# A change to a kernel

A Trainium2 kernel in raw Bass. Each change is traced through the code before it is run; then its result is given, and at the end why.

## The inputs

From the reference program:

~~~python
D_MODEL = 1024
BATCH = 1
SEQ = 256
DEPTH = 2
CHUNK = 64
Q_BLOCK = 128
D_MIX = D_MODEL
D_FF = 2816
CONV_K = 4
EPS = 1e-6
ROPE_THETA = 10000.0
GDN_HEADS = 4
GDN_DK = 64
GDN_DV = 64
GDN_QK_W = GDN_HEADS * GDN_DK
GDN_W = GDN_HEADS * GDN_DV
DIFF_HEADS = 4
DIFF_DH = 32
DIFF_DV = 2 * DIFF_DH
DIFF_QK_W = 2 * DIFF_HEADS * DIFF_DH
DIFF_W = DIFF_HEADS * DIFF_DV
SSD_HEADS = 4
SSD_P = 64
SSD_N = 128
SSD_G = 2
SSD_W = SSD_HEADS * SSD_P
MLSTM_HEADS = 4
MLSTM_DH = 64
MLSTM_W = MLSTM_HEADS * MLSTM_DH
IN_SPLITS = (GDN_QK_W, GDN_QK_W, GDN_W, GDN_W, GDN_HEADS, GDN_HEADS,
             DIFF_QK_W, DIFF_QK_W, DIFF_W,
             SSD_W, SSD_W + 2 * SSD_G * SSD_N, SSD_HEADS,
             MLSTM_W, MLSTM_W, MLSTM_W, MLSTM_W, MLSTM_HEADS, MLSTM_HEADS)
IN_COLS = sum(IN_SPLITS)
_first_inputs = first_inputs
_narrow_inputs = first_inputs
HEAD_DIM = 64
RET_HEADS = 4
RET_DK = 64
RET_DV = 128
DIL_HEADS = 4
SB_HEADS = 4
IN_WIDTH = sum(IN_SIZES)
BLOCK = 128
def setup_inputs(seed=0):
    out = dict(first_inputs(seed))
    for name, value in second_inputs(seed + 1).items():
        if name != "x":
            out[name + "_2"] = value
    return out
def setup_inputs(seed=0):
    import zlib
    import numpy as np
    out = dict(_drawn_inputs(seed))
    spreads = {}
    factors = {'b_ada_2': 2.992}
    for name, (base, spread) in spreads.items():
        noise = np.random.default_rng([zlib.crc32(name.encode()), seed]).standard_normal(out[name].shape)
        drawn = base * np.exp(spread * noise) if base else spread * noise
        out[name] = jnp.asarray(drawn.astype(out[name].dtype))
    for name, factor in factors.items():
        out[name] = (out[name] * factor).astype(out[name].dtype)
    return out
~~~

## The kernel

This version passes the check below. Parts that the changes do not touch are left out, as marked.

~~~python
from contextlib import ExitStack
import numpy as np
import concourse.bass as bass
from concourse import mybir
F32 = mybir.dt.float32
F32R = mybir.dt.float32r
BF16 = mybir.dt.bfloat16
ALU = mybir.AluOpType
ACT = mybir.ActivationFunctionType
AX = mybir.AxisListType.X
P = 128
SEQ = 256
TILES = SEQ // P
D = 1024
KT = D // P
# ... lines 16 to 50 left out
FEATURE1 = (0, 1, 3, 6, 7, 8, 10, 11)
MIX1, MIX2 = (IN1 + WO) // SLOTS, (IN2 + WO) // SLOTS
C_IDENT, C_TRIU, C_ONES, C_SU, C_BLOCK = 0, 128, 256, 384, 512
C_MT = 640
C_NEGM = C_MT + 7 * 128
C_NEGD = C_NEGM + 128
C_SGN = C_NEGD + 384
C_ROPE = C_SGN + 12
N1 = C_ROPE + 64
C2_SL, C2_NEGC, C2_CNT, C2_RET, C2_ROT = 0, 128, 512, 896, 896 + 4 * 384
N2 = C2_ROT + 2 * 2 * 2 * 32
NBASE = C_BLOCK
R_SPB, R_ALOG, R_IB, R_DSK, R_LAM, R_LI, R_GAIN = 0, 12, 24, 28, 32, 160, 162
NR = R_GAIN + D
F_CONV, F_CB = 0, 48
NFP = 54
ARENA = 23376
class Steps:
    def __init__(self, sem, names):
        self.sem, self.names, self.turn = sem, names.split(), 0
        assert len(set(self.names)) == len(self.names)
    def at(self, name, use):
        return use * len(self.names) + (self.names.index(name) + 1)
    def done(self, name):
        assert self.names[self.turn] == name, (self.names[self.turn], name)
        self.turn = (self.turn + 1) % len(self.names)
        return self.sem
def over(ap, shape, *dims):
    for d in dims:
        ap = ap.unsqueeze(d)
    return ap.to_broadcast(shape)
def build(nc, t, out):
    ctx = ExitStack()
    def sb(name, shape, dt=F32):
        return ctx.enter_context(nc.sbuf_tensor(name, shape, dt))
    def sem(name):
        return ctx.enter_context(nc.semaphore(name))
    def steps(name, names):
        return Steps(sem(name), names)
    ps = ctx.enter_context(nc.psum_tensor("ps", [P, 8, 512], F32))
    x = sb("x", [P, TILES, D])
    tok = sb("tok", [P, TILES, D])
    hT = sb("hT", [P, 2, KT, SEQ], F32R)
    hT_hi, hT_lo = hT[:, 0, :, :], hT[:, 1, :, :]
    raw = sb("raw", [P, SLOTS, KT * FB])
    w_hi = sb("w_hi", [P, UBUF, UNIT], F32R)
    w_lo = sb("w_lo", [P, UBUF, UNIT], F32R)
    hidden = sb("hidden", [P, 2, 2 * SEQ])
    silu_g, act = hidden[:, 0, :], hidden[:, 1, :]
    act_hi = sb("act_hi", [P, FB // P, SEQ], F32R)
    act_lo = sb("act_lo", [P, FB // P, SEQ], F32R)
    entry_hi = sb("entry_hi", [P, UNIT], F32R)
    rows = sb("rows", [P, 2, D])
    arena_at = nc.sbuf_base
    arena = sb("arena", [P, ARENA])
    exit_hi, entry_lo, exit_lo = (nc.alloc_sbuf_tensor_at(name, [P, UNIT], F32R, offset=arena_at + 4 * at) for name, at in (
        ("exit_hi", EXIT_HI), ("entry_lo", ENTRY_LO), ("exit_lo", EXIT_LO)))
    base = sb("base", [P, NBASE])
    stat = sb("stat", [P, 8])
    stats, mean_var = sb("stats", [P, 9]), sb("mean_var", [P, 2])
    IDENT, TRIU = base[:, C_IDENT:C_IDENT + P], base[:, C_TRIU:C_TRIU + P]
    ONES, SU = base[:, C_ONES:C_ONES + P], base[:, C_SU:C_SU + P]
    TU = base[:, C_TRIU:C_TRIU + SEQ]
    x_first, x_ready = sem("x_first"), sem("x_ready")
    base_in = sem("base_in")
    settled = sem("settled")
    rows_in = sem("rows_in")
    raw_in = [sem(f"raw_in{i}") for i in range(SLOTS)]
    unit_first = sem("unit_first")
    unit_hi, unit_lo = sem("unit_hi"), sem("unit_lo")
    unit_done = sem("unit_done")
    silu_done, act_ready = sem("silu_done"), sem("act_ready")
    gate_part, gate_sum = sem("gate_part"), sem("gate_sum")
    up_part, up_sum = sem("up_part"), sem("up_sum")
    act_split, act_rest = sem("act_split"), sem("act_rest")
    proj_evac = sem("proj_evac")
    pre_t = steps("pre_t", "trans0a trans0b trans1a trans1b")
    pre_a, pre_ra = steps("pre_a", "hi0a hi0b hi1a hi1b"), steps("pre_ra", "ssq0 root0 ssq1a part1 ssq1b root1")
    pre_v, pre_rv = steps("pre_v", "lo0a lo1a lo0b lo1b"), steps("pre_rv", "rstd0 tok0a tok0b rstd1 tok1a tok1b")
    acc_half, acc_bank = sem("acc_half"), sem("acc_bank")
# ... lines 131 to 137 stand in the diff
    resid = steps("resid", "gained0 added0 gained1 added1")
    out_v = steps("out_v", "gained0 added0 gained1 added1")
    mod_p = steps("mod_p", "biased scale gain bias shift")
    def settle(eng):
        eng.sem_inc(settled, 1)
    def acc(tile):
        return ps[:, 2 * tile:2 * tile + 2, :]
    def ring(w, B, j):
        return w[:, (B + (j[1] if isinstance(j, tuple) else j)) % UBUF, :]
    def is_first(j):
        return not isinstance(j, tuple) and j == 0
    def is_last(B, j):
        return not isinstance(j, tuple) and B + j == LAST[B]
    def hi_of(B, j):
        return entry_hi[:] if is_first(j) else exit_hi[:] if is_last(B, j) else ring(w_hi, B, j)
    def lo_of(B, j):
        return entry_lo[:] if is_first(j) else exit_lo[:] if is_last(B, j) else ring(w_lo, B, j)
    def hi_unit(a, B, j, slot, loads, half, width=UNIT):
        if B == j == 0:
            a.wait_ge(unit_first, 16)
        elif half == 0 or B == 0 and j == 1:
            a.wait_ge(raw_in[slot], loads * 16)
        if not is_first(j) and not is_last(B, j):
            a.wait_ge(unit_done, B + (j - UBUF + 1 + CREDIT if not isinstance(j, tuple) else j[0] + (j[1] - UBUF + 1 + CREDIT)))
        nc.scalar.activation(hi_of(B, j)[:, 0:width], raw[:, slot, half * UNIT:half * UNIT + width],
                             ACT.Copy).then_inc(unit_hi, 1)
    def lo_unit(v, B, j, slot, half, width=UNIT):
        v.wait_ge(unit_hi, B + (j + 1 if not isinstance(j, tuple) else j[0] + (j[1] + 1)))
        nc.vector.tensor_tensor(lo_of(B, j)[:, 0:width], raw[:, slot, half * UNIT:half * UNIT + width],
                                hi_of(B, j)[:, 0:width].bitcast(F32), ALU.subtract).then_inc(unit_lo, 1)
    def first_hi(a, B, loads):
        hi_unit(a, B, 0, 0, loads[0] + 1, 0)
    def first_lo(v, B):
        lo_unit(v, B, 0, 0, 0)
    def unit_ready(pe, which, B, j):
        n = 1 + (CREDIT if which is unit_lo else 0)
        pe.wait_ge(which, B + (j + n if not isinstance(j, tuple) else j[0] + (j[1] + n)))
    def feature_unit(pe, B, j, bank, half):
        h_, l_ = (w.rearrange("p (k n) -> p k n", k=4) for w in (hi_of(B, j), lo_of(B, j)))
        unit_ready(pe, unit_hi, B, j)
        for s in range(2):
            o, c = ps[:, bank, s * SEQ:(s + 1) * SEQ], slice(s * P, (s + 1) * P)
            for k in range(4):
                nc.tensor.matmul(o, h_[:, k, c], hT_hi[:, 4 * half + k, :], start=(half == s == k == 0), stop=False)
                nc.tensor.matmul(o, h_[:, k, c], hT_lo[:, 4 * half + k, :], start=False, stop=False)
        unit_ready(pe, unit_lo, B, j)
        for s in range(2):
            o, c = ps[:, bank, s * SEQ:(s + 1) * SEQ], slice(s * P, (s + 1) * P)
            for k in range(4):
                last = nc.tensor.matmul(o, l_[:, k, c], hT_hi[:, 4 * half + k, :], start=False,
                                        stop=(half == s == 1 and k == 3))
        last.then_inc(unit_done, 1)
    def wide_unit(pe, B, j, bank, half):
        h_, l_ = (w.rearrange("p (k n) -> p k n", k=4) for w in (hi_of(B, j), lo_of(B, j)))
        def both_ends(stop):
            for s in range(2):
                o, c = ps[:, bank + s, :].rearrange("p (z t) -> p z t", z=2), slice(s * P, (s + 1) * P)
                for k in range(4):
                    last = nc.tensor.matmul(o, h_[:, k, c], hT[:, :, 4 * half + k, :], start=(half == k == 0),
                                            stop=stop and k == 3)
            return last
        def low_weights():
            for s in range(2):
                c = slice(s * P, (s + 1) * P)
                for k in range(4):
                    last = nc.tensor.matmul(ps[:, bank + s, 0:SEQ], l_[:, k, c], hT_hi[:, 4 * half + k, :], start=False,
                                            stop=False)
            return last
        if half == 0:
            unit_ready(pe, unit_hi, B, j)
            both_ends(False)
            unit_ready(pe, unit_lo, B, j)
            low_weights().then_inc(unit_done, 1)
        else:
            unit_ready(pe, unit_lo, B, j)
            low_weights()
            both_ends(True).then_inc(unit_done, 1)
    def entry_pair(pe, B, g, banks, place):
        def products(j, w, z, end, start=False, stop=False):
            w = w(B, j).rearrange("p (k n) -> p k n", k=4)
# ... lines 218 to 248 left out
    def token_unit(pe, B, j, bank, half, width=FB, chunks=4):
        h_, l_ = (w[:, 0:chunks * width].rearrange("p (k n) -> p k n", k=chunks) for w in (hi_of(B, j), lo_of(B, j)))
        end = half == 1 or chunks == KT
        unit_ready(pe, unit_hi, B, j)
        for tile in range(TILES):
            o, c = ps[:, bank, tile * width:(tile + 1) * width], slice(tile * P, (tile + 1) * P)
            for k in range(chunks):
# ... lines 256 to 258 left out
        for tile in range(TILES):
            o, c = ps[:, bank, tile * width:(tile + 1) * width], slice(tile * P, (tile + 1) * P)
            for k in range(chunks):
                last = nc.tensor.matmul(o, hT_hi[:, 4 * half + k, c], l_[:, k, :], start=False,
                                        stop=(end and tile == 1 and k == chunks - 1))
# ... lines 264 to 379 left out
        def split_act(n, done, home=act_hi):
# ... lines 381 to 465 left out
    def transposes_pe(tile):
        for k in range(KT):
            c = (k % 2) * SEQ + tile * P
            last = nc.tensor.transpose(ps[:, 4 + k // 2, c:c + P], tok[:, tile, k * P:(k + 1) * P], IDENT)
# ... lines 470 to 478 left out
    def split_wait(pe, g, part, name):
        S, use = ({"hi": pre_a, "lo": pre_v}[part], g) if g < 6 else ({"hi": pre2_a, "lo": pre2_v}[part], g - 6)
        pe.wait_ge(S.sem, S.at(part + name, use))
# ... lines 482 to 490 left out
        return acc(tile).rearrange("p b (k t) -> p b k t", k=4)
    def tile_of(w, tile):
        return w[:, :, tile * P:(tile + 1) * P].rearrange("p (b k) t -> p b k t", b=2)
    def x_wait(eng, g, tile, bank=1):
        if g == tile == 0:
            eng.wait_ge(x_first, 16)
        else:
            eng.wait_ge(x_ready, g * 16 + (8 if tile == 0 else 12 + 4 * bank) if g else 16)
    def keep(n):
        for _ in range(n):
            nc.tensor.matmul(ps[:, 5, :], IDENT.bitcast(BF16)[:, 0:P], TU.bitcast(BF16), start=True, stop=True)
    TOKEN_BANKS = (("0a", 0, 0), ("0b", 0, 1), ("1a", 1, 0), ("1b", 1, 1))
    FIRST_BANKS = (TOKEN_BANKS[0], TOKEN_BANKS[2], TOKEN_BANKS[1], TOKEN_BANKS[3])
    def pre_pe(pe, g):
        if g:
            keep(9)
            pe.wait_ge(post_v.sem, post_v.at("gained1b", g - 1))
            keep(4)
            pe.wait_ge(x_ready, g * 16 + 16)
            keep(2)
        for name, tile, bank in TOKEN_BANKS:
            pe.wait_ge(pre_rv.sem, pre_rv.at(f"tok{name}", g))
            for k in range(4):
                last = nc.tensor.transpose(tile_bank(tile)[:, bank, k, :],
                                           tok[:, tile, (4 * bank + k) * P:(4 * bank + k + 1) * P], IDENT)
            last.then_inc(pre_t.done(f"trans{name}"), 1)
            if g and name == "0b":
                keep(1)
        if g:
            keep(1)
    def pre_hi(a, g):
        for name, tile, bank in TOKEN_BANKS:
            a.wait_ge(pre_t.sem, pre_t.at(f"trans{name}", g))
            nc.scalar.activation(tile_of(hT_hi, tile)[:, bank], tile_bank(tile)[:, bank], ACT.Copy).then_inc(
                pre_a.done(f"hi{name}"), 1)
    def pre_lo(v, g):
        for name, tile, bank in FIRST_BANKS:
            v.wait_ge(pre_a.sem, pre_a.at(f"hi{name}", g))
            nc.vector.tensor_tensor(tile_of(hT_lo, tile)[:, bank], tile_bank(tile)[:, bank],
                                    tile_of(hT_hi, tile)[:, bank].bitcast(F32), ALU.subtract).then_inc(
                                        pre_v.done(f"lo{name}"), 1)
    def pre_act(a, g, between=None):
        def after(name):
            a.wait_ge(pre_ra.sem, pre_ra.at(name, g))
        if g == 0:
            nc.scalar.activation(stat[:, 7:8], one[:], ACT.Sqrt)
        x_wait(a, g, 0)
        nc.scalar.activation(hidden[:].rearrange("p a b -> p (a b)"), x[:, 0, :], ACT.Square,
                             accum_out=stat[:, 2:3]).then_inc(pre_ra.done("ssq0"), 1)
        after("ssq0")
        nc.scalar.activation(stat[:, 2:3], stat[:, 2:3], ACT.Sqrt, scale=1.0 / D,
                             bias=eps[:, 0:1]).then_inc(pre_ra.done("root0"), 1)
        x_wait(a, g, 1, 0)
        nc.scalar.activation(hidden[:, 0, :], x[:, 1, 0:512], ACT.Square,
                             accum_out=stat[:, 3:4]).then_inc(pre_ra.done("ssq1a"), 1)
        after("ssq1a")
        nc.scalar.activation(stat[:, 3:4], stat[:, 3:4], ACT.Identity, scale=1.0 / D,
                             bias=eps[:, 0:1]).then_inc(pre_ra.done("part1"), 1)
        x_wait(a, g, 1)
        nc.scalar.activation(hidden[:, 1, :], x[:, 1, 512:D], ACT.Square,
                             accum_out=stat[:, 6:7]).then_inc(pre_ra.done("ssq1b"), 1)
        after("ssq1b")
        nc.scalar.activation(stat[:, 3:4], stat[:, 6:7], ACT.Sqrt, scale=1.0 / D,
                             bias=stat[:, 3:4]).then_inc(pre_ra.done("root1"), 1)
        if between:
            between()
        pre_hi(a, g)
    def pre_dve(v, g):
        v.wait_ge(rows_in, g * 16 + 16)
        for name, tile, bank in TOKEN_BANKS:
            rstd, c = stat[:, 2 + tile:3 + tile], slice(bank * 512, (bank + 1) * 512)
            if bank == 0:
                x_wait(v, g, tile)
                v.wait_ge(pre_ra.sem, pre_ra.at(f"root{tile}", g))
                nc.vector.reciprocal(rstd, rstd).then_inc(pre_rv.done(f"rstd{tile}"), 1)
                v.wait_ge(pre_rv.sem, pre_rv.at(f"rstd{tile}", g))
            nc.vector.scalar_tensor_tensor(tok[:, tile, c], x[:, tile, c], rstd, rows[:, 1, c], ALU.mult,
                                           ALU.mult).then_inc(pre_rv.done(f"tok{name}"), 1)
        pre_lo(v, g)
    def turned(tile):
        return tok[:, tile, :].rearrange("p (b k t) -> p b k t", b=2, k=4)
    def pre2_pe(pe, g):
        h = g - 6
        keep(3)
        if h:
            gate_pe(pe, h)
        for name, tile, bank in TOKEN_BANKS:
            pe.wait_ge(x_ready, g * 16 + (8, 8, 12, 16)[2 * tile + bank])
            for k in range(4):
                last = nc.tensor.transpose(tile_bank(tile)[:, bank, k, :], x[:, tile, (4 * bank + k) * P:(4 * bank + k + 1) * P],
                                           IDENT)
            last.then_inc(pre2_t.done(f"trans{name}"), 1)
            if name == "0b" and h:
                keep(3)
            elif name == "0b":
                gate_pe(pe, h)
# ... lines 587 to 594 stand in the diff
        h = g - 6
# ... lines 596 to 619 stand in the diff
                                    tile_of(hT_hi, tile)[:, bank].bitcast(F32), ALU.subtract).then_inc(
                                        pre2_v.done(f"lo{name}"), 1)
    def post_act(a, g, which, weight, ready):
        def after(name):
            a.wait_ge(post_a.sem, post_a.at(name, g))
        nc.scalar.activation(stat[:, 7:8], one[:], ACT.Sqrt).then_inc(post_a.done("table"), 1)
        for tile, come in enumerate(((acc_half, g + 1), (post_v.sem, post_v.at("gained1a", g)))):
            a_, b_ = stat[:, tile:tile + 1], stat[:, 4 + tile:5 + tile]
            a.wait_ge(*come)
            nc.scalar.activation(hidden[:, 0, :], acc(tile)[:, 0, :], ACT.Square,
                                 accum_out=a_).then_inc(post_a.done(f"ssq{tile}a"), 1)
            after(f"ssq{tile}a")
            nc.scalar.activation(a_, a_, ACT.Identity, scale=1.0 / (D * weight ** 2),
                                 bias=eps[:, which:which + 1]).then_inc(post_a.done(f"part{tile}"), 1)
            if tile == 0:
                a.wait_ge(post_v.sem, post_v.at("gained0b", g))
            else:
                a.wait_ge(*ready)
            nc.scalar.activation(hidden[:, 1, :], acc(tile)[:, 1, :], ACT.Square,
                                 accum_out=b_).then_inc(post_a.done(f"ssq{tile}b"), 1)
            after(f"ssq{tile}b")
            nc.scalar.activation(a_, b_, ACT.Sqrt, scale=1.0 / (D * weight ** 2), bias=a_).then_inc(
                post_a.done(f"root{tile}"), 1)
    def post_dve(v, g):
        def weighed(tile, bank):
            c = slice(bank * 512, (bank + 1) * 512)
            nc.vector.tensor_tensor(tok[:, tile, c], acc(tile)[:, bank, :], rows[:, 0, c], ALU.mult).then_inc(
                post_v.done(f"gained{tile}{'ab'[bank]}"), 1)
        def added(tile, c, n):
            nc.vector.scalar_tensor_tensor(x[:, tile, c], tok[:, tile, c], stat[:, tile:tile + 1], x[:, tile, c],
                                           ALU.mult, ALU.add).then_inc(x_ready, n)
        def rooted(tile):
            v.wait_ge(post_a.sem, post_a.at(f"root{tile}", g))
            nc.vector.reciprocal(stat[:, tile:tile + 1], stat[:, tile:tile + 1]).then_inc(post_v.done(f"rstd{tile}"), 1)
            v.wait_ge(post_v.sem, post_v.at(f"rstd{tile}", g))
        v.wait_ge(rows_in, g * 16 + 32)
        v.wait_ge(acc_half, g + 1)
        weighed(0, 1)
        v.wait_ge(post_a.sem, post_a.at("ssq0a", g))
        weighed(0, 0)
        v.wait_ge(acc_bank, g + 1)
        weighed(1, 0)
        rooted(0)
        added(0, slice(0, D), 8)
        v.wait_ge(post_a.sem, post_a.at("ssq1b", g))
        weighed(1, 1)
        rooted(1)
        for i in range(2):
            added(1, slice(i * 512, (i + 1) * 512), 4)
    def ln_act(a, h):
        nc.scalar.activation(stat[:, 7:8], one[:], ACT.Sqrt).then_inc(ln_a.done("table"), 1)
        a.wait_ge(ln_v.sem, ln_v.at("neg0", h))
        nc.scalar.activation(hidden[:].rearrange("p a b -> p (a b)"), tok[:, 0, :], ACT.Square,
                             bias=stat[:, 0:1], accum_out=stat[:, 2:3]).then_inc(ln_a.done("ssq0"), 1)
        a.wait_ge(ln_a.sem, ln_a.at("ssq0", h))
        nc.scalar.activation(stat[:, 2:3], stat[:, 2:3], ACT.Sqrt, scale=1.0 / D,
                             bias=eps[:, 2:3]).then_inc(ln_a.done("root0"), 1)
        a.wait_ge(ln_v.sem, ln_v.at("bias0", h))
        nc.scalar.activation(x[:, 0, :], tok[:, 0, :], ACT.Identity, scale=stat[:, 2:3], bias=stat[:, 0:1]).then_inc(x_ready, 8)
        nc.scalar.activation(hidden[:, 0, :], tok[:, 1, 0:512], ACT.Square, scale=-1.0, bias=stats[:, 1:2],
                             accum_out=stats[:, 2:3]).then_inc(ln_a.done("ssq1a"), 1)
    def ln_root(a, h):
        a.wait_ge(ln_v.sem, ln_v.at("mean1", h))
        nc.scalar.activation(stat[:, 3:4], mean_var[:, 1:2], ACT.Sqrt, bias=eps[:, 2:3]).then_inc(ln_a.done("root1"), 1)
    def ln_dve(v, h, ready):
        two = "p (b n) -> p b n"
        def after(name):
            v.wait_ge(ln_v.sem, ln_v.at(name, h))
        def bank(i, out=None):
            c, b = slice(i * 512, (i + 1) * 512), "ab"[i]
            nc.vector.tensor_tensor(tok[:, 1, c], acc(1)[:, i, :], gate_row[:, c], ALU.mult).then_inc(
                ln_v.done(f"gated1{b}"), 1)
            after(f"gated1{b}")
            nc.vector.scalar_tensor_tensor(tok[:, 1, c], x[:, 1, c], ALPHA, tok[:, 1, c], ALU.mult, ALU.add,
                                           accum_out=out).then_inc(ln_v.done(f"mixed1{b}"), 1)
            after(f"mixed1{b}")
        def rooted(tile):
            v.wait_ge(ln_a.sem, ln_a.at(f"root{tile}", h))
            nc.vector.reciprocal(stat[:, 2 + tile:3 + tile], stat[:, 2 + tile:3 + tile]).then_inc(ln_v.done(f"rstd{tile}"), 1)
            after(f"rstd{tile}")
        v.wait_ge(gate_a, h + 1)
        v.wait_ge(acc_half, h + 7)
        nc.vector.tensor_tensor(tok[:, 0, :].rearrange(two, b=2), acc(0), gate_row.rearrange(two, b=2),
                                ALU.mult).then_inc(ln_v.done("gated0"), 1)
        after("gated0")
        nc.vector.scalar_tensor_tensor(tok[:, 0, :], x[:, 0, :], ALPHA, tok[:, 0, :], ALU.mult, ALU.add,
                                       accum_out=stat[:, 0:1]).then_inc(ln_v.done("mixed0"), 1)
        after("mixed0")
        nc.vector.tensor_scalar(stat[:, 0:1], stat[:, 0:1], -1.0 / D, None, ALU.mult).then_inc(ln_v.done("neg0"), 1)
        v.wait_ge(acc_bank, h + 7)
        bank(0, stat[:, 4:5])
        nc.vector.tensor_scalar(stats[:, 1:2], stat[:, 4:5], 1.0 / 512, None, ALU.mult).then_inc(ln_v.done("mean1a"), 1)
        rooted(0)
        nc.vector.tensor_tensor(stat[:, 0:1], stat[:, 0:1], stat[:, 2:3], ALU.mult).then_inc(ln_v.done("bias0"), 1)
        v.wait_ge(*ready)
        bank(1)
        nc.vector.bn_stats(stats[:, 3:9], tok[:, 1, 512:D]).then_inc(ln_v.done("stats1b"), 1)
        v.wait_ge(one_set, 6)
        v.wait_ge(ln_a.sem, ln_a.at("ssq1a", h))
        after("stats1b")
        nc.vector.bn_aggr(mean_var[:], stats[:]).then_inc(ln_v.done("mean1"), 1)
        if h < GROUPS - 1:
            rooted(1)
            for i in range(2):
                c = slice(i * 512, (i + 1) * 512)
                nc.vector.tensor_scalar(x[:, 1, c], tok[:, 1, c], mean_var[:, 0:1], stat[:, 3:4], ALU.subtract,
                                        ALU.mult).then_inc(x_ready, 4)
            return
        v.wait_ge(rows_in, 12 * 16 + 16)
        v.wait_ge(x_ready, 12 * 16 + 8)
        affine(v, out_v, 0, 0, 0)
        affine(v, out_v, 0, 0, 1)
        after("mean1")
        nc.vector.scalar_tensor_tensor(x[:, 1, :], tok[:, 1, :], mean_var[:, 0:1], rows[:, 0, :], ALU.subtract,
                                       ALU.mult).then_inc(out_v.done("gained1"), 1)
        rooted(1)
        v.wait_ge(out_v.sem, out_v.at("gained1", 0))
        nc.vector.scalar_tensor_tensor(x[:, 1, :], x[:, 1, :], stat[:, 3:4], rows[:, 1, :], ALU.mult,
                                       ALU.add).then_inc(out_v.done("added1"), 1)
    def affine(v, S, use, tile, which):
        if which == 0:
            nc.vector.tensor_tensor(x[:, tile, :], x[:, tile, :], rows[:, 0, :], ALU.mult).then_inc(S.done(f"gained{tile}"), 1)
        else:
            v.wait_ge(S.sem, S.at(f"gained{tile}", use))
            nc.vector.tensor_tensor(x[:, tile, :], x[:, tile, :], rows[:, 1, :], ALU.add).then_inc(S.done(f"added{tile}"), 1)
    def resid_dve(v, g, tile, which):
        if tile == which == 0:
            v.wait_ge(rows_in, g * 16 + 16)
        affine(v, resid, g - 7, tile, which)
    def mixer_load(sp, B, ends, n, src, width=KT * FB):
        sp.wait_ge(unit_lo, B + (CREDIT + (ends[n - SLOTS] if n >= SLOTS else (-6, -4, -2, 0)[n])))
        sp.dma_start(raw[:, n % SLOTS, 0:width], src).then_inc(raw_in[n % SLOTS], 16)
    def mixer_units(ends, n):
        first = ends[n - 1] if n else 0
        return [(j, j - first) for j in range(first, ends[n])]
    def mixer_hi(a, B, ends, n, loads):
        for j, half in mixer_units(ends, n):
            width = UNIT if ends[n] - (ends[n - 1] if n else 0) == 2 else KT * SMALL
            hi_unit(a, B, j, n % SLOTS, loads[n % SLOTS] + (n // SLOTS + 1), half, width)
    def mixer_lo(v, B, ends, n):
        for j, half in mixer_units(ends, n):
            width = UNIT if ends[n] - (ends[n - 1] if n else 0) == 2 else KT * SMALL
            lo_unit(v, B, j, n % SLOTS, half, width)
    def scores_T(bank, kT_s, qT_t, h):
# ... lines 764 to 846 left out
    mix = tok
# ... lines 848 to 857 left out
    T1 = steps("mix1_t", "narrow sums rows_n kk_0 kk_1 kk_2 kk qk_0 qk_1 qk_2 qk x0 rope_t rows_a map00 map01 map02 map03 rows_m map10 map11 "
                         "map12 map13 qk_m_0 qk_m_1 qk_m_2 qk_m o_m trans_d vt rows_s xt_s o_d cb o_s u1 l21 transA u2 o_g transB "
                         "transC")
    A1 = steps("mix1_a", "narrow silu_qk sq sp_e ea eb sp_l silu_v gc root dec_g xi dqk exp_d0 dec_m em exp_d1 lam den pT silu_x "
                         "dec_s xs silu_s o_d sq_d root_d u1 hiA sq_sm u2 root_sm o_g hiB sq0 root0 hiC")
    V1 = steps("mix1_v", "cq0 cq1 cq2 conv_q ck0 ck1 ck2 conv_k sp_in sp_sgn sp_abs sp_u sp_um sp_em sp_ru sp_corr sp_max "
# ... lines 864 to 868 left out
    G1 = steps("mix1_g", "dec_g ra1 rb1 rc1 rd1 re1 rf1 ra2 rb2 rc2 rd2 re2 rf2 dec_m dec_s xdt")
# ... lines 870 to 873 left out
        ks, bank, _, _ = mix1_parts[name]
# ... lines 875 to 881 left out
    narrow = tok[0:SMALL, 0, 0:512]
    def mixer1_sp(sp, B, l, extra):
        at = 0
        for n in range(IN1 + WO):
# ... lines 886 to 889 left out
            elif n < IN1:
# ... lines 891 to 895 left out
    def mixer1_pe(pe, B, l, g):
        def after(S, name):
            pe.wait_ge(S.sem, S.at(name, l))
        def evicted(n):
            pe.wait_ge(proj_evac, l * IN1 + n + 5)
        def project(n, halfway=None):
            pe.wait_ge(proj_evac, l * IN1 + n + 3)
            for j, half in mixer_units(ENDS1, n):
# ... lines 904 to 908 left out
                elif n == SMALL_AT:
                    narrow_unit(pe, B, j, 6 + n % 2, SMALL)
                elif n in FEATURE1:
# ... lines 912 to 916 left out
        def head_scores(name, first, kT, qT):
            def part(h, t_, s_, o):
                return nc.tensor.matmul(o, kT[head(h), h // 2, t_:t_ + P], qT[head(h), h // 2, s_], start=True, stop=True)
            low, high, all_ = slice(0, P), slice(P, SEQ), slice(0, SEQ)
            for h in range(2):
                part(h, 0, all_, ps[:, first + h, 0:SEQ])
            for h in range(2):
                part(h, P, high, ps[:, first + h, SEQ:384]).then_inc(T1.done(f"{name}_{h}"), 1)
# ... lines 925 to 927 left out
            part(2, P, high, ps[:, first + 2, SEQ:384]).then_inc(T1.done(f"{name}_2"), 1)
            part(3, 0, high, ps[:, first + 1, 384:512])
            after(T1, f"{name}_2")
            part(3, P, high, ps[:, first + 2, 384:512]).then_inc(T1.done(name), 1)
# ... lines 932 to 1178 left out
    def mixer1_act(a, B, loads, l):
        def after(S, name):
            a.wait_ge(S.sem, S.at(name, l))
# ... lines 1182 to 1186 left out
        def evict(n):
# ... lines 1188 to 1194 left out
            elif n in feature_homes:
                last = nc.scalar.activation(feature_homes[n], two(bank), ACT.Copy,
                                            scale=64.0 ** -0.5 if n == 7 else 1.0)
            elif n == 9:
# ... lines 1199 to 1212 left out
        def softmax_exp(c):
            after(V1, f"nmax_d{c}")
            for j in range(4 * c, 4 * c + 4):
                for tile, part in enumerate((slice(0, P), slice(P, 384))):
                    last = nc.scalar.activation(dS[:, j, part], dS[:, j, part], ACT.Exp, scale=32.0 ** -0.5,
                                                bias=rmax[:, tile, j:j + 1], accum_out=coef[:, tile, j:j + 1])
            last.then_inc(A1.done(f"exp_d{c}"), 1)
        def silu_s(chunks, name):
            after(V1, "conv_x" if name == "silu_x" else "conv_c")
            for c in chunks:
                last = nc.scalar.activation(cv[:, 6 + c, :], cv[:, 6 + c, :], ACT.Silu, bias=fp[:, F_CB + c:F_CB + c + 1])
# ... lines 1224 to 1246 left out
        nc.scalar.activation(sp_e, sp_c, ACT.Exp, scale=-1.0).then_inc(A1.done("sp_e"), 1)
        nc.scalar.activation(ea, par[:, R_ALOG:R_ALOG + 12], ACT.Exp).then_inc(A1.done("ea"), 1)
        nc.scalar.activation(beta, small[:, :, 0:H], ACT.Exp, scale=-1.0).then_inc(A1.done("eb"), 1)
# ... lines 1250 to 1259 left out
        nc.scalar.activation(rn, rn, ACT.Sqrt).then_inc(A1.done("root"), 1)
# ... lines 1261 to 1282 left out
        nc.scalar.activation(dT2, dT2, ACT.Exp, scale=-1.0).then_inc(A1.done("dec_m"), 1)
# ... lines 1284 to 1360 left out
    def convolve(v, after, chunks, names, between=None):
        for c in chunks:
# ... lines 1363 to 1365 left out
        for k in range(1, 4):
# ... lines 1367 to 1369 left out
            for c in chunks:
# ... lines 1371 to 1374 left out
    def mixer1_dve(v, B, l):
        def after(S, name):
            v.wait_ge(S.sem, S.at(name, l))
# ... lines 1378 to 1439 left out
        def norm_apply(name, c, gains):
            h_ = slice(c.start // 64, c.stop // 64)
            after(A1, "root" + name)
# ... lines 1443 to 1504 left out
        after(A1, "root")
# ... lines 1506 to 1675 left out
    def mixer1_pool(p, l):
        def after(S, name):
            p.wait_ge(S.sem, S.at(name, l))
# ... lines 1679 to 1702 left out
    m2.at = max(m2.at, N1 - NBASE + NR + NFP)
# ... lines 1704 to 1706 left out
    m2.at = max(m2.at, PART_AT)
    part = m2.take(2, SEQ)
    m2.at = mark2
# ... lines 1710 to 1728 left out
    T2 = steps("mix2_t", "zt0 zt1 zt2 zt between qkt_d sc_d0 sc_d1 sc_d2 sc_d o_b qkt_r trans_d o_d sc_r0 sc_r1 sc_r2 sc_r o_r transA transB transC")
    A2 = steps("mix2_a", "abs_b e_b l_b rqk_d exp_b o_b exp_d rqk_r pT hiA root_r hiB hiC")
    V2 = steps("mix2_v", "sp_b t_b ra1 rb1 rc1 rd1 re1 rf1 exp_arg ra2 rb2 rc2 rd2 re2 rf2 mask_d max_d sub_d cnt_d sum_d rec_d "
                         "o_d w_r stats_r aggr_r var_r loA rstd_r norm_r gated loB loC")
    G2 = steps("mix2_g", "keep a")
    def chunk_sp(sp, n, k, stage):
        if k is first_chunk:
            sp.wait_ge(x_ready, stage * 16 + 16)
# ... lines 1737 to 1752 left out
    def cols_pool(p, n):
        def after(name):
            p.wait_ge(mod_p.sem, mod_p.at(name, n))
        scale = modc[:, n, KT:2 * KT]
# ... lines 1757 to 1760 left out
        nc.gpsimd.tensor_scalar(scale, scale, 1.0, None, ALU.add).then_inc(mod_p.done("scale"), 1)
        after("scale")
        nc.gpsimd.tensor_tensor(gb[:, n, 0, :], lnc[:, n, 0, :], scale, ALU.mult).then_inc(mod_p.done("gain"), 1)
        nc.gpsimd.tensor_tensor(gb[:, n, 1, :], lnc[:, n, 1, :], scale, ALU.mult).then_inc(mod_p.done("bias"), 1)
        after("bias")
        nc.gpsimd.tensor_tensor(gb[:, n, 1, :], gb[:, n, 1, :], modc[:, n, 0:KT], ALU.add).then_inc(mod_p.done("shift"), 1)
    def gate_pe(pe, h):
        pe.wait_ge(mod_p.sem, mod_p.at("biased", h))
        for k in range(KT):
            last = row_of(ps[:, 6 + k // 4, (k % 4) * P:(k % 4 + 1) * P], modc[:, h, 2 * KT + k:2 * KT + k + 1])
        last.then_inc(gate_t, 1)
    def gate_act(a, h, half):
        a.wait_ge(gate_t, h + 1)
        if h:
            a.wait_ge(ln_v.sem, ln_v.at("gated1b", h - 1))
        nc.scalar.activation(gate_row.rearrange("p (b n) -> p b n", b=2), ps[:, 6:8, :], ACT.Identity,
                             scale=0.5 if half else 1.0, bias=half1[:] if half else one[:]).then_inc(gate_a, 1)
# ... lines 1778 to 1783 left out
        ks, bank, _, _ = mix_parts[name]
# ... lines 1785 to 1791 left out
    def mixer2_pe(pe, B, l, g):
        def after(S, name):
            pe.wait_ge(S.sem, S.at(name, l))
# ... lines 1795 to 1839 left out
        def between_b():
            after(G2, "keep")
# ... lines 1842 to 1920 left out
    def mixer2_act(a, B, loads, l, gate):
        def after(S, name):
            a.wait_ge(S.sem, S.at(name, l))
        def evict(n):
            a.wait_ge(unit_done, B + (ENDS2[n] + CREDIT))
            two = ps[:, 4 + n % 2, :].rearrange("p (a b) -> p a b", a=2)
            func, scale = ACT.Copy, 1.0
            if n < 2:
                to, scale = sqk[:, 2 * n:2 * n + 2, :], 1.0 if n else 64.0 ** -0.5
            elif n < 6:
                at = (n - 2 + 2) % 4 * SEQ
                to = rot_in[:, :, at:at + SEQ]
            elif n < 8:
                to = v_b if n == 6 else v_2
            elif n < 10:
                to = v_r[:, :, (n - 8) * SEQ:(n - 7) * SEQ]
            else:
                to, func = g_r[:, :, (n - 10) * SEQ:(n - 9) * SEQ], ACT.Silu
            nc.scalar.activation(to, two, func, scale=scale).then_inc(proj_evac, 1)
# ... lines 1940 to 1960 left out
        nc.scalar.activation(b3, b3, ACT.Exp, scale=-1.0).then_inc(A2.done("e_b"), 1)
# ... lines 1962 to 1964 left out
        nc.scalar.activation(b3, b3, ACT.Ln, bias=one[:, 0:1]).then_inc(A2.done("l_b"), 1)
# ... lines 1966 to 1982 left out
        nc.scalar.activation(b2, b2, ACT.Exp, scale=64.0 ** -0.5).then_inc(A2.done("exp_d"), 1)
# ... lines 1984 to 2005 left out
    def mixer2_dve(v, B, l):
        def after(S, name):
            v.wait_ge(S.sem, S.at(name, l))
# ... lines 2009 to 2111 left out
    def mixer2_pool(p, l):
        def after(S, name):
            p.wait_ge(S.sem, S.at(name, l))
        after(V2, "t_b")
        d_ = diag(b3)
        nc.gpsimd.tensor_tensor(d_, d_, over(SU, [P, H, 2, P], 1, 1), ALU.mult).then_inc(G2.done("keep"), 1)
# ... lines 2118 to 2151 left out
    def _(sp):
        sp.dma_start(x[:, 0, :], t["x"][0:P, :]).then_inc(x_first, 16)
        sp.dma_start(rows[:, 1, :], t["rows"][0:1, D:2 * D].to_broadcast([P, D])).then_inc(rows_in, 16)
        sp.dma_start(x[:, 1, :], t["x"][P:SEQ, :]).then_inc(x_ready, 16)
# ... lines 2156 to 2167 left out
        def half_rows(g):
            sp.wait_ge(x_ready, g * 16 + 16)
# ... lines 2170 to 2256 left out
    def _(v):
# ... lines 2258 to 2285 left out
        for l in range(DEPTH):
# ... lines 2287 to 2289 left out
            chunks = (lambda k: chunk_dve(v, 4, k)) if l == 0 else None
            ffn_dve(v, B[0], l * 2 + 4, chunks, (lambda tile, which: resid_dve(v, g, tile, which)) if l else None)
# ... lines 2292 to 2299 left out
            chunks = (lambda k: chunk_dve(v, 5, k)) if l == 0 else None
            ffn_dve(v, B[2], l * 2 + 5, chunks, lambda tile, which: resid_dve(v, g + 2, tile, which))
# ... lines 2302 to 2420 left out
~~~

## The check

Each version is built for the chip and then run in the instruction-level simulator with its race detector on. The run must end, and the outputs must be finite and agree with the reference within bounds. A version can fail by a data race, a semaphore race, a deadlock, NaN or inf, wrong values, a read of memory that it has not written, or a refusal by the build. The simulator fills memory that was never written with NaN and refuses most reads of bytes that still belong to an earlier tile.

## Change 1, to the kernel above

~~~diff
--- before.py
+++ after.py
@@ -131,7 +131,7 @@
     post_a = steps("post_a", "table ssq0a part0 ssq0b root0 ssq1a part1 ssq1b root1")
     post_v = steps("post_v", "gained0b gained0a gained1a rstd0 gained1b rstd1")
     pre2_t = steps("pre2_t", "trans0a trans0b trans1a trans1b")
-    pre2_a, pre2_v = steps("pre2_a", "t0a t0b hi0a hi1a hi0b hi1b"), steps("pre2_v", "t1a t1b lo0a lo1a lo0b lo1b")
+    pre2_a, pre2_v = steps("pre2_a", "t0a hi0a t1a_end hi1a t0b hi0b hi1b"), steps("pre2_v", "t1a t1b t0b_end lo0a lo1a lo0b lo1b")
     ln_v = steps("ln_v", "gated0 mixed0 neg0 gated1a mixed1a mean1a rstd0 bias0 gated1b mixed1b stats1b mean1 rstd1")
     ln_a = steps("ln_a", "table ssq0 root0 ssq1a root1")
     gate_t, gate_a = sem("gate_t"), sem("gate_a")
@@ -587,8 +587,8 @@
         keep(4)
         pe.wait_ge(pre2_v.sem, pre2_v.at("t1a", h))
         keep(2)
-    def affine_of(tile, bank):
-        for k in range(4):
+    def affine_of(tile, bank, chunks=range(4)):
+        for k in chunks:
             n = 4 * bank + k
             yield tok[:, tile, n * P:(n + 1) * P], tile_bank(tile)[:, bank, k, :], n
     def pre2_act(a, g, root=None):
@@ -596,24 +596,35 @@
         a.wait_ge(mod_p.sem, mod_p.at("shift", h))
         if root:
             root()
-        for name, tile, bank in TOKEN_BANKS[:2]:
+        def modulated(name, tile, bank, done, chunks):
             a.wait_ge(pre2_t.sem, pre2_t.at(f"trans{name}", h))
-            for to, from_, n in affine_of(tile, bank):
+            for to, from_, n in affine_of(tile, bank, chunks):
                 last = nc.scalar.activation(to, from_, ACT.Identity, scale=gb[:, h, 0, n:n + 1], bias=gb[:, h, 1, n:n + 1])
-            last.then_inc(pre2_a.done(f"t{name}"), 1)
-        for name, tile, bank in FIRST_BANKS:
-            S = pre2_v if tile else pre2_a
-            a.wait_ge(S.sem, S.at(f"t{name}", h))
+            last.then_inc(pre2_a.done(done), 1)
+        def high(name, tile, bank):
             nc.scalar.activation(tile_of(hT_hi, tile)[:, bank], turned(tile)[:, bank], ACT.Copy).then_inc(
                 pre2_a.done(f"hi{name}"), 1)
+        modulated("0a", 0, 0, "t0a", range(4))
+        a.wait_ge(pre2_a.sem, pre2_a.at("t0a", h))
+        high("0a", 0, 0)
+        modulated("1a", 1, 0, "t1a_end", range(2, 4))
+        a.wait_ge(pre2_v.sem, pre2_v.at("t1a", h))
+        a.wait_ge(pre2_a.sem, pre2_a.at("t1a_end", h))
+        high("1a", 1, 0)
+        modulated("0b", 0, 1, "t0b", range(2))
+        a.wait_ge(pre2_v.sem, pre2_v.at("t0b_end", h))
+        a.wait_ge(pre2_a.sem, pre2_a.at("t0b", h))
+        high("0b", 0, 1)
+        high("1b", 1, 1)
     def pre2_dve(v, g):
         h = g - 6
         v.wait_ge(mod_p.sem, mod_p.at("shift", h))
-        for name, tile, bank in TOKEN_BANKS[2:]:
+        for name, tile, bank, done, chunks in (("1a", 1, 0, "t1a", range(2)), ("1b", 1, 1, "t1b", range(4)),
+                                               ("0b", 0, 1, "t0b_end", range(2, 4))):
             v.wait_ge(pre2_t.sem, pre2_t.at(f"trans{name}", h))
-            for to, from_, n in affine_of(tile, bank):
+            for to, from_, n in affine_of(tile, bank, chunks):
                 last = nc.vector.tensor_scalar(to, from_, gb[:, h, 0, n:n + 1], gb[:, h, 1, n:n + 1], ALU.mult, ALU.add)
-            last.then_inc(pre2_v.done(f"t{name}"), 1)
+            last.then_inc(pre2_v.done(done), 1)
         for name, tile, bank in FIRST_BANKS:
             v.wait_ge(pre2_a.sem, pre2_a.at(f"hi{name}", h))
             nc.vector.tensor_tensor(tile_of(hT_lo, tile)[:, bank], turned(tile)[:, bank],
~~~

### Trace

1. Hunks, in order.
   - Step lists: `pre2_a` goes from 6 names to 7 (`t0a hi0a t1a_end hi1a t0b hi0b hi1b`). `pre2_v` goes from 6 to 7 (`t1a t1b t0b_end lo0a lo1a lo0b lo1b`).
   - `affine_of` gains `chunks`, which selects 128-column pieces of one PSUM bank and of `tok`.
   - `pre2_act`: ACT does all of 0a, copies hi0a, does pieces 2-3 of 1a, copies hi1a, does pieces 0-1 of 0b, then copies hi0b and hi1b.
   - `pre2_dve`: DVE does pieces 0-1 of 1a, all of 1b, and pieces 2-3 of 0b. The low parts are unchanged.

2. Does `Steps.done` accept the new order? It asserts `self.names[self.turn] == name`. The ACT calls run t0a, hi0a, t1a_end, hi1a, t0b, hi0b, hi1b, exactly the list. The DVE calls run t1a, t1b, t0b_end, then lo0a, lo1a, lo0b, lo1b through `FIRST_BANKS`, again the list. Names are unique within each list, and each group makes seven increments. `at(name, h)` is 7h + index + 1, so for h=0 t0b_end is 3 and for h=1 it is 10. The build-time assertion holds.

3. Which PSUM banks are touched? `acc(tile)` is `ps[:, 2 * tile:2 * tile + 2, :]`, split as `p b (k t) -> p b k t` with k=4, so 0a is bank 0, 0b bank 1, 1a bank 2 and 1b bank 3. Each piece k is 128 fp32, 512 bytes of the 2 KiB bank, on all 128 partitions. Pieces of one name therefore share a bank and all four quadrants. Before the change ACT read banks 0 and 1 and DVE read banks 2 and 3, with no bank shared. Now banks 1 and 2 are each read by both engines.

4. Are the new operands legal? The ACT form is the same Identity activation with `[P, 1]` scale and bias from `gb`, reading fp32 PSUM and writing SBUF. The DVE form is the same `tensor_scalar` with two fp32 pointer scalars and one PSUM tensor input. Only tile and piece indices differ; n runs 2-3 for ACT on 1a, 4-5 for ACT on 0b and 6-7 for DVE on 0b, all inside 0-7.

5. Are all pieces of `tok` written before the high copies read them? hi0a waits t0a, which counts the ACT writes of pieces 0-3. hi1a waits `pre2_v.at("t1a")` (DVE pieces 0-1) and `pre2_a.at("t1a_end")` (ACT pieces 2-3). hi0b waits `t0b_end` and `t0b`. hi1b has lost its own wait on t1b, but the value 3 for `t0b_end` can only be reached after t1b has made its increment. Every read is covered.

6. Are the low subtractions covered? lo0b reads `turned(0)[:, 1]`, half of it written by DVE itself. DVE waits for hi0b, and ACT issued hi0b only after `t0b_end` had arrived, so the DVE writes are complete. lo1a is covered the same way through hi1a, and lo0a and lo1b through hi0a and hi1b. That question closes with `v.wait_ge(pre2_a.sem, pre2_a.at(f"hi{name}", h))`.

7. Can the new writers of `tok` overtake older readers? DVE now writes `tok[:, 0, 768:1024]`. In the LN, ACT reads `tok[:, 0, :]` in the activation that increments `x_ready` by 8. PE waits for that count before trans0b, and DVE waits for trans0b. ACT now writes `tok[:, 1, 256:512]`. The LN's DVE reads that in the op that adds 4 to `x_ready`; PE waits for 12 before trans1a, and ACT waits for trans1a. Both are ordered.

8. Is a cycle possible? ACT at `t1a_end` waits for trans1a only. PE needs `x_ready` 12 for it, which the LN on DVE supplies after root1. `root()` still runs before any modulated piece. Past the opening wait on `mod_p`'s `shift`, DVE's t1a, t1b and t0b_end wait for PE alone, and ACT's waits on t1a and t0b_end are met by them. PE's wait on t1a likewise depends only on DVE. No cycle shows.
   Consumers through `split_wait` name hi and lo steps whose relative order is kept. hi0a can now be signalled before bank 1 has been read. The consuming calls are left out, so nothing rests on this.

9. Does anything keep ACT and DVE apart on bank 2? DVE runs `wait_ge(pre2_t ... trans1a)` and then reads `tile_bank(1)[:, 0, 0..1, :]`. ACT runs `modulated("1a", 1, 0, "t1a_end", range(2, 4))`, whose only wait is the same trans1a, and reads pieces 2 and 3. The wait on `pre2_v.at("t1a", h)` comes after these activations, so it guards hi1a, a read of `tok`, and not the PSUM read. DVE has no wait on `pre2_a` before t1a. The two reads are unordered both ways.

10. Can they really coincide? Tile 1 is the late tile: trans1a needs `x_ready` 12, which follows `rooted(1)` in the LN. ACT has already issued `root()`, and during DVE's reciprocal, x pieces and the PE transposes it works through four pieces of 0a and hi0a. Both engines can be waiting when trans1a's increment lands. Exact times are not computed here, but no line excludes overlap for h=0 or later.

11. Is read against read harmful? The Trainium skill's PSUM page states that a bank collision involves any two of the three engines on one bank × quadrant, a ScalarE read with a VectorE read included, even at disjoint columns. It raises `PSUM_COLLISION` and can return wrong data to the readers. Disjoint 512-byte pieces therefore do not help. The surrounding code observes this rule: `post_dve` waits for `ssq0a` before `weighed(0, 0)`, where both sides only read bank 0, and `post_act` waits for `gained0b` before squaring bank 1.

12. Bank 1 for 0b: ACT reads pieces 0-1 after hi1a, having waited for t1a and not for t0b_end. DVE reads pieces 2-3 after t1b, with only trans0b as a new wait. ACT's wait on `t0b_end` follows its own PSUM reads. This is a second unordered pair on one bank.

13. Weighing: values, step counts, `tok` ordering and progress all hold, so neither wrong arithmetic nor a deadlock is expected. The fault is the pair of shared banks, met first on bank 2 at h=0, or at bank 1 shortly after. The remaining doubt is whether the detector counts read-read sharing of a bank; the waits in `post_act` and `post_dve` suggest that it matters. The forecast is a PSUM bank conflict between ACT and DVE.

Verdict before the run: it fails with a data race (chance of passing: 17 in 100).

### Result

The version failed with a data race.

~~~text
PsumBankConflict: PSUM bank conflict (core 0): Activation READ(ps) and the earlier DVE READ(ps) both use PSUM bank 2, partitions 0-31, and nothing orders them: the earlier instruction is DVE instruction #1160 and engine Activation is only synchronized with DVE instructions through #1157.
Prior Instruction I-13125 : DVE TensorScalarPtr out=[dt.float32@tok_set+1152:[[2048, 128], [1, 128]]] in=[dt.float32@ps_set+1152:[[4096, 128], [1, 128]], dt.float32@gb_set+1:[[96, 128], [1, 1]], dt.float32@gb_set+9:[[96, 128], [1, 1]]] op0=AluOpType.mult reverse0=False op1=AluOpType.add reverse1=False apply_transpose=False is_tensor_scalar_addr=False is_scalar_tensor_tensor=False is_tensor_tensor_scan=False negate_second_output=False  update:S[pre2_v]++1
Current Instruction I-10548 : ACT Activation wait:S[pre2_t]>=3 out=[dt.float32@tok_set+1280:[[2048, 128], [1, 128]]] in=[dt.float32@ps_set+1280:[[4096, 128], [1, 128]], dt.float32@gb_set+10:[[96, 128], [1, 1]], dt.float32@gb_set+2:[[96, 128], [1, 1]], 0] func=ActivationFunctionType.Identity 
~~~

## Trying a fix

Steps 9 and 11 found it: bank 2 is `1a`, DVE #1160 is I-13125 (piece 1), and Activation I-10548 (piece 2) waits only for `pre2_t` 3. ACT must wait for `t1a` first. Step 12's bank 1 needs DVE to wait for ACT's `t0b` before `t0b_end`.

~~~diff
--- before.py
+++ after.py
@@ -608,6 +608,6 @@
         a.wait_ge(pre2_a.sem, pre2_a.at("t0a", h))
         high("0a", 0, 0)
+        a.wait_ge(pre2_v.sem, pre2_v.at("t1a", h))
         modulated("1a", 1, 0, "t1a_end", range(2, 4))
-        a.wait_ge(pre2_v.sem, pre2_v.at("t1a", h))
         a.wait_ge(pre2_a.sem, pre2_a.at("t1a_end", h))
         high("1a", 1, 0)
@@ -622,4 +622,6 @@
         for name, tile, bank, done, chunks in (("1a", 1, 0, "t1a", range(2)), ("1b", 1, 1, "t1b", range(4)),
                                                ("0b", 0, 1, "t0b_end", range(2, 4))):
+            if name == "0b":
+                v.wait_ge(pre2_a.sem, pre2_a.at("t0b", h))
             v.wait_ge(pre2_t.sem, pre2_t.at(f"trans{name}", h))
             for to, from_, n in affine_of(tile, bank, chunks):
~~~

Bank 2 is read by DVE and then ACT, bank 1 by ACT and then DVE. ACT reaches `t0b` needing only `t1a`, which DVE issues before its new wait, so no cycle arises. The counts stay seven per group, and `hi0b` still follows `t0b_end`. The remaining risk is a left-out PE consumer that takes the earlier `hi0a` as proof that bank 1 is free. A pass is likely. Chance of passing: 86 in 100.

The patched version passed the check.

The run confirms that the two waits satisfy the check; the patched version was not run on a chip. The patch cures the fault by ordering each bank's two reads, and keeps the split. It gives up overlap within `1a` and within `0b`. No run tested the version without the bank 1 wait, so its need rests on the code: as step 12 found, nothing else orders that pair. The forecast's "needing only `t1a`" is true of DVE's steps alone: ACT's `t0b` also waits for trans0b.

## Why change 1 failed

The rule is the one in the message and in the Trainium skill's PSUM page: two engines may not access one bank × quadrant at once, two reads at disjoint columns included. Before the change, `TOKEN_BANKS[:2]` on ACT and `TOKEN_BANKS[2:]` on DVE protected these lines: no bank was shared.

On a chip, overlapping reads would raise `PSUM_COLLISION` and mostly return wrong data, as the page measured; whether these two overlap in time is not run.

The trace in hindsight. Step 9 decided it, and step 11 supplied the rule.

Steps 8 and 10 are false for h=0, the reported group. "which the LN on DVE supplies after root1" and "follows `rooted(1)` in the LN": there g=6, the count is 6·16 + 12 = 108, and `post_dve` of g=5 likely supplies it, since its call is left out; the LN can supply it only from h=1. Step 7's "In the LN" has the same limit. "ACT has already issued `root()`" is unsupported for h=0: the call sites are left out.

The first result settles that the checker counts two reads. The second pair, bank 1 in step 12, was never reported by a run; the patched version orders it together with bank 2, and passes. That pass also bears on step 8's open point: signalling hi0a before bank 1 has been read caused no failure there.

To carry over. When two of TensorE, ScalarE and VectorE touch one PSUM bank and quadrant, check that a wait or a chain of waits orders every pair of their accesses there, disjoint columns and two reads included; a wait that an engine makes only after its own PSUM reads does not hold those reads back.
